# A change to a kernel

A Trainium2 kernel in Tile for eight cores. Each change is traced through the code before it is run; then its result is given, and at the end why.

## The inputs

From the reference program:

~~~python
D_MODEL = 1024
BATCH = 1
SEQ = 256
DEPTH = 2
N_MEM = 256
POOL_WINDOWS = (2, 4, 8, 16)
N_POOL_GROUPS = 4
POOL_WIDTH = D_MODEL // 2
POOL_GROUP = POOL_WIDTH // N_POOL_GROUPS
CONV_WIDTH = D_MODEL // 2
CONV_K = 3
N_XHEADS = 4
XHEAD_DIM = D_MODEL // N_XHEADS
D_FF = 2816
N_EXPERTS = 8
TOP_K = 2
D_FF_EXPERT = 3584
EPS = 1e-6
N_DENSE = (DEPTH + 1) // 2
N_MOE = DEPTH // 2
IN_WIDTH = POOL_WIDTH + 3 * CONV_WIDTH + 2 * D_MODEL
kernel_name = "hybrid_pool_shortconv_xattn_moe"
_drawn_inputs = setup_float32
def setup_float32(seed: int = 0) -> dict:
    key = jax.random.key(0)
    ks = jax.random.split(key, 32)
    f32 = jnp.float32
    def nrm(k, shape, fan_in):
        return jax.random.normal(k, shape, f32) * (fan_in ** -0.5)
    def gain(k, shape):
        return 1.0 + 0.05 * jax.random.normal(k, shape, f32)
    return {
        "x": jax.random.normal(ks[0], (BATCH, SEQ, D_MODEL), f32),
        "mem": jax.random.normal(ks[1], (BATCH, N_MEM, D_MODEL), f32),
        "g_mix": gain(ks[2], (DEPTH, D_MODEL)),
        "w_in": nrm(ks[3], (DEPTH, D_MODEL, IN_WIDTH), D_MODEL),
        "w_pool_group": nrm(ks[4], (DEPTH, N_POOL_GROUPS, POOL_GROUP, POOL_GROUP), POOL_GROUP),
        "pool_scale": gain(ks[5], (DEPTH, POOL_WIDTH)),
        "w_pool_out": nrm(ks[6], (DEPTH, POOL_WIDTH, D_MODEL), POOL_WIDTH),
        "conv_w": nrm(ks[7], (DEPTH, CONV_K, CONV_WIDTH), CONV_K),
        "w_conv_out": nrm(ks[8], (DEPTH, CONV_WIDTH, D_MODEL), CONV_WIDTH),
        "w_mix_out": nrm(ks[9], (DEPTH, D_MODEL, D_MODEL), D_MODEL),
        "g_xattn": gain(ks[10], (DEPTH, D_MODEL)),
        "g_mem": gain(ks[11], (DEPTH, D_MODEL)),
        "w_xq": nrm(ks[12], (DEPTH, D_MODEL, D_MODEL), D_MODEL),
        "w_xk": nrm(ks[13], (DEPTH, D_MODEL, D_MODEL), D_MODEL),
        "w_xv": nrm(ks[14], (DEPTH, D_MODEL, D_MODEL), D_MODEL),
        "w_xo": nrm(ks[15], (DEPTH, D_MODEL, D_MODEL), D_MODEL),
        "g_ffn": gain(ks[16], (DEPTH, D_MODEL)),
        "w_ff_gate": nrm(ks[17], (N_DENSE, D_MODEL, D_FF), D_MODEL),
        "w_ff_up": nrm(ks[18], (N_DENSE, D_MODEL, D_FF), D_MODEL),
        "w_ff_down": nrm(ks[19], (N_DENSE, D_FF, D_MODEL), D_FF),
        "w_router": nrm(ks[20], (N_MOE, D_MODEL, N_EXPERTS), D_MODEL),
        "w_e_gate": nrm(ks[21], (N_MOE, N_EXPERTS, D_MODEL, D_FF_EXPERT), D_MODEL),
        "w_e_up": nrm(ks[22], (N_MOE, N_EXPERTS, D_MODEL, D_FF_EXPERT), D_MODEL),
        "w_e_down": nrm(ks[23], (N_MOE, N_EXPERTS, D_FF_EXPERT, D_MODEL), D_FF_EXPERT),
        "g_final": gain(ks[24], (D_MODEL,)),
    }
def setup_float32(seed=0):
    import zlib
    import numpy as np
    out = dict(_drawn_inputs(seed))
    spreads = {}
    factors = {'g_xattn': 3.273, 'g_mem': 2.887}
    for name, (base, spread) in spreads.items():
        noise = np.random.default_rng([zlib.crc32(name.encode()), seed]).standard_normal(out[name].shape)
        drawn = base * np.exp(spread * noise) if base else spread * noise
        out[name] = __import__('jax').numpy.asarray(drawn.astype(out[name].dtype))
    for name, factor in factors.items():
        out[name] = (out[name] * factor).astype(out[name].dtype)
    return out
def setup_inputs():
    return {k: jnp.asarray(v).astype(jnp.bfloat16) for k, v in setup_float32(0).items()}
~~~

## The kernel

This version passes the check below. Parts that the changes do not touch are left out, as marked.

~~~python
import numpy as np
import ml_dtypes
import concourse.bass as bass
from concourse import mybir
BF = mybir.dt.bfloat16
F16 = mybir.dt.float16
F32 = mybir.dt.float32
I32 = mybir.dt.int32
ACT = mybir.ActivationFunctionType
ALU = mybir.AluOpType
AX = mybir.AxisListType
E8 = ("core_a", "core_b", "hbm")
EPS = 1e-6
CAPS = (88, 56, 56, 56)
ALL8 = [list(range(8))]
SBUF_BYTES = 212960
def input_shard_spec():
    return {
        "x": (None, None, E8),
        "g_mix": (None, E8),
        "g_xattn": (None, E8),
        "w_pool_out": (None, None, E8),
# ... lines 23 to 31 left out
        "w_ff_down": (None, E8, None),
        "w_router": (None, E8, None),
        "w_e_gate": (None, E8, None, None),
        "w_e_up": (None, E8, None, None),
        "w_e_down": (None, E8, None, None),
    }
def const_tables():
    bf = ml_dtypes.bfloat16
    ident = np.eye(128, dtype=np.float32)
    tri = (np.arange(128)[:, None] < np.arange(128)[None, :]).astype(np.float32)
    i = np.arange(128)
    gq = (i[:, None] % 32 == i[None, :] % 32).astype(np.float32)
    iota = np.broadcast_to(np.arange(256, dtype=np.float32), (128, 256))
    shared = np.concatenate([ident, tri, gq, iota], axis=1).astype(bf)
    band = np.zeros((8, 128, 2, 256), np.float32)
    t = np.arange(256)
    for r in range(8):
        w = 2 ** (r // 2 + 1)
        m = ((t[:, None] <= t[None, :]) & (t[:, None] > t[None, :] - w)) / np.minimum(t[None, :] + 1, w)
        m = m - np.eye(256)
        band[r] = m.reshape(2, 128, 256).transpose(1, 0, 2)
    own = np.full((8, 128, 2), -1.0, np.float32)
    onehot = np.zeros((8, 128, 8), np.float32)
    for r in range(8):
        for j in range(32):
            own[r, 32 * (r % 4) + j, r // 4] = 128 + j
        onehot[r, :, r] = 1.0
    row16 = np.broadcast_to((112.0 + i % 16)[None, :, None], (8, 128, 1))
    per = np.concatenate([band.reshape(8, 128, 512), own, onehot, row16], axis=2).astype(bf)
    return shared, per
class Packer:
    def __init__(self, pool):
        self.pool = pool
        self.used = []
        self.n = 0
        self.cache = {}
    def place(self, nbytes, p0, p1):
        nbytes = (nbytes + 31) // 32 * 32
        busy = sorted((o, o + s) for o, s, a, b in self.used if a <= p1 and b >= p0)
        off = 0
        for lo, hi in busy:
# ... lines 73 to 78 left out
    def tile(self, shape, dt, p0, p1, name, off=None):
# ... lines 80 to 86 left out
        return self.pool.tile(shape, dt, name=f"{name}_{self.n}", offset=off)
def kernel(tc, ins, outs):
    with tc.manual_schedule():
        kernel_body(tc, ins, outs)
def kernel_body(tc, ins, outs):
    nc = tc.nc
    V, S, G, PE = nc.vector, nc.scalar, nc.gpsimd, nc.tensor
    shared_np, per_np = const_tables()
    shared_d = nc.inline_tensor(shared_np, name="shared_tab")
    per_d = nc.inline_tensor(per_np, name="percore_tab")
    pid_s = nc.sync.partition_id()
    pid_pe = nc.tensor.partition_id()
    pid_v = nc.vector.partition_id()
    with tc.sbuf_pool(name="sb", bufs=1) as sb, tc.psum_pool(name="ps", bufs=7) as psp:
        pk = Packer(sb)
        T = pk.tile
        def bank(name, dt=F32):
            return psp.tile([128, 512 if dt == F32 else 1024], dt, name=name, tag="bank")
        def warm(n):
            wp = bank("warm_ps")
            for _ in range(n):
                PE.matmul(wp[:], wsrc[0][:, 0:128], wsrc[0][:, 0:512], start=True, stop=True)
        wrm = T([128, 512], BF, 0, 0, "wrm")
        G.memset(wrm[:], 0.0)
        wsrc = [wrm]
        def mm(out, lhsT, rhs, start, stop):
            return PE.matmul(out, lhsT, rhs, start=start, stop=stop)
        plan = [((2, "x"), 3), ((3, "x"), 3), ((4, "x"), 4), ((4, "c"), 3), ((4, "m"), 2), ((5, "x"), 3), ((5, "s"), 2), ((6, "k"), 23)]
        chunk_phase = [key[0] for key, n in plan for _ in range(n)]
        assert len(chunk_phase) == 43
        chunk_off = [pk.place(2048 if c in (38, 42) else 4096, ph, 9) for c, ph in enumerate(chunk_phase)]
        for nm, sz, p0 in (("eactm", 28 * 88 * 2, 7), ("eacto", 28 * 56 * 2, 7), ("opart", 4096, 6), ("hgm", 8 * 88 * 2, 6), ("hgo", 8 * 56 * 2, 6)):
            p1 = {"eactm": 9, "eacto": 9, "opart": 10, "hgm": 7, "hgo": 7}[nm]
# ... lines 120 to 125 left out
        gate = [None]
        def after(inst):
            gate[0] = inst
        def load(out, in_):
            i = nc.sync.dma_start(out=out, in_=in_)
            if gate[0] is not None:
                tc.add_manual_dep(i.ins, gate[0].ins.name, mybir.DependencyInfo(mybir.DependencyClass.Sync, mybir.DependencyReason.DATA), reason="pace")
                gate[0] = None
            return i
        def load_chunk():
            c = next_chunk[0]
            next_chunk[0] += 1
            if c < 28:
                i, w, src, nm = (c // 2, wgc, eg, "wg") if c % 2 == 0 else (c // 2, wuc, eu, "wu")
                w[i] = T([128, 8, 256], BF, 0, 0, f"{nm}{i}", off=chunk_off[c])
                load(w[i][:], src[:, :, 256 * i : 256 * i + 256])
            else:
                i = c - 28
                if i < 7:
                    nf, f0, nn, n0 = 4, 4 * i, 512, 0
                else:
                    j, f0, nn = (i - 7) % 4, 8 * ((i - 7) % 4), 256
                    nf, n0 = 8 if j < 3 else 4, 512 + 256 * ((i - 7) // 4)
                wdc[i] = T([128, nf, nn], BF, 0, 0, f"wd{i}", off=chunk_off[c])
                load(wdc[i][:], ed[:, f0 : f0 + nf, n0 : n0 + nn])
        def moe_loads(key):
            for k, n in plan:
                if k == key:
                    for _ in range(n):
                        load_chunk()
        xo = T([128, 2, 128], BF, 0, 0, "xo")
        nc.scalar.dma_start(out=xo[:], in_=ins["x"][0].rearrange("(p j) c -> p j c", j=2))
        tab = T([128, 640], BF, 0, 10, "tab")
        nc.scalar.dma_start(out=tab[:], in_=shared_d[:, :])
        ident, tri, gq, iota = tab[:, 0:128], tab[:, 128:256], tab[:, 256:384], tab[:, 384:640]
        gall_bf = T([128, 6], BF, 0, 6, "gall_bf")
        with nc.allow_non_contiguous_dma(reason="small vectors"):
            nc.scalar.dma_start(out=gall_bf[:, 0:2], in_=ins["g_mix"][:, :].rearrange("l p -> p l"))
        per = T([128, 523], BF, 0, 10, "per")
        band = per[:, 0:512].rearrange("p (a t) -> p a t", a=2)
        own_bf, onehot, row16 = per[:, 512:514], per[:, 514:522], per[:, 522:523]
        gme_bf = T([128, 2, 8], BF, 0, 4, "gme_bf")
        gf1_bf = T([128, 8], BF, 0, 10, "gf1_bf")
        psc_bf = T([128, 2, 4], BF, 0, 4, "psc_bf")
        cw_bf = T([128, 6], BF, 0, 4, "cw_bf")
        wr_bf = T([128, 8], BF, 0, 10, "wr_bf")
        gfin = T([128, 256], BF, 0, 10, "gfin")
        def win_load(l, w):
            src = ins["w_in"][l]
            a = src[:, 0:2048].rearrange("(p k) (s c) -> p k s c", k=8, s=4)
            b = src[:, 2048:4096].rearrange("(p k) (s c) -> p k s c", k=8, s=2)
            for s in (1, 3, 0, 2):
                load(w[:, :, 64 * s : 64 * s + 64], a[:, :, s, bass.ds(pid_s * 64, 64)])
            yield
            for s in range(2):
                load(w[:, :, 256 + 128 * s : 384 + 128 * s], b[:, :, s, bass.ds(pid_s * 128, 128)])
                yield
        win0 = T([128, 8, 512], BF, 0, 1, "win0")
        with nc.allow_non_contiguous_dma(reason="small vectors"):
            wl0 = win_load(0, win0)
            next(wl0)
            nc.scalar.dma_start(out=psc_bf[:], in_=ins["pool_scale"][:, :].rearrange("l (g p) -> p l g", p=128))
            nc.scalar.dma_start(out=cw_bf[64:128, :].rearrange("p (l k) -> p l k", l=2), in_=ins["conv_w"][:, :, :].rearrange("l k c -> c l k"))
        def small_vecs():
            with nc.allow_non_contiguous_dma(reason="small vectors"):
                load(gall_bf[:, 2:4], ins["g_xattn"][:, :].rearrange("l p -> p l"))
                load(gme_bf[:], ins["g_mem"][:, :].rearrange("l (p k) -> p l k", k=8))
                load(gall_bf[:, 4:6], ins["g_ffn"][:, bass.ds(pid_s * 128, 128)].rearrange("l p -> p l"))
        def late_vecs():
            with nc.allow_non_contiguous_dma(reason="small vectors"):
                load(gf1_bf[:], ins["g_ffn"][1].rearrange("(k p) -> p k", p=128))
                load(wr_bf[:], ins["w_router"][0])
                gf2 = ins["g_final"].rearrange("(o q f) -> o q f", o=1, q=4)
                for q in range(4):
                    load(gfin[32 * q : 32 * q + 32, :], gf2[0, q : q + 1].to_broadcast([32, 256]))
        ident16t = T([128, 128], F16, 0, 6, "ident16")
        V.tensor_copy(out=ident16t[:], in_=ident)
        ident16 = ident16t[:]
        ones = T([128, 128], BF, 0, 10, "ones")
        V.memset(ones[:], 1.0)
        mhalf2 = T([128, 2], F32, 0, 10, "mhalf2")
        G.memset(mhalf2[:], -0.5)
        onesf = T([128, 1], F32, 0, 10, "onesf")
        V.memset(onesf[:], 1.0)
        wpo, wcv, wmx, wgp = [], [], [], []
        def pool_load(l):
            d = T([128, 4, 128], BF, 0, 4, f"wgp{l}")
            load(d[:], ins["w_pool_group"][l].rearrange("g c d -> c g d"))
            a = T([128, 4, 128], BF, 0, 4, f"wpo{l}")
            load(a[:], ins["w_pool_out"][l].rearrange("(g p) c -> p g c", p=128))
            wpo.append(a), wgp.append(d)
        def conv_load(l):
            b = T([128, 4, 128], BF, 0, 4, f"wcv{l}")
            load(b[:], ins["w_conv_out"][l].rearrange("(p k) c -> p k c", k=4))
            wcv.append(b)
        def mix_load(l):
            c = T([128, 8, 128], BF, 0, 4, f"wmx{l}")
            load(c[:], ins["w_mix_out"][l].rearrange("(p k) c -> p k c", k=8))
            wmx.append(c)
# ... lines 225 to 229 left out
        def load_k(l):
            load(wk[l][:], ins["w_xk"][l].rearrange("(p k) c -> p k c", k=8))
        def load_q(l):
            load(wq[l][:], ins["w_xq"][l].rearrange("(p k) c -> p k c", k=8))
        def load_mem():
            load(mt0[:], ins["mem"][0].rearrange("(t p) d -> p t d", p=128))
        def load_vo():
            load(wv[:], ins["w_xv"][0].rearrange("(p k) c -> p k c", k=8))
            load(wo[:], ins["w_xo"][0].rearrange("(a p) n -> p a n", p=128))
        NS = 34
# ... lines 240 to 243 left out
        xT = [T([128, 8, 256], F16, 0, 5 + 5 * i, f"xT{i}") for i in range(2)]
# ... lines 245 to 249 left out
        bufs = [vwr, ag_p, ag_c, ag_m, xT[0], xT[1], sst[0], sst[1], ag_s, rcv, xl]
        with tc.collective(replica_groups=ALL8, shared_outs=[b[:] for b in bufs], sems=NS) as cc:
            sem_i = [0]
            def xchg(out, in_, acquire, **kw):
                s = cc.sems[sem_i[0]]
                sem_i[0] += 1
                inc = cc.remote_dma_broadcast_einops(out, in_, remote_sem=s, **kw)
                cc.wait_inc(s, inc, acquire=[acquire])
            def rstd_pow(out, ss):
                V.tensor_scalar(out, ss, 1.0 / 1024, EPS, op0=ALU.mult, op1=ALU.add)
                n = out.shape[-1]
                G.tensor_tensor(out=out, in0=out, in1=mhalf2[:, 0:n], op=ALU.pow)
            ghalf = T([128, 6], F32, 0, 6, "ghalf")
            gall = T([128, 6], F32, 0, 6, "gall")
            V.tensor_copy(out=gall[:, 0:2], in_=gall_bf[:, 0:2])
            xc = T([128, 256], F32, 0, 10, "xc")
            warm(7)
            pt = bank("xo_ps", BF)
            for j in range(2):
                PE.transpose(pt[:, 128 * j : 128 * j + 128], xo[:, j, :], ident)
            V.tensor_copy(out=xc[:].rearrange("c (p j) -> c j p", j=2), in_=pt[:, 0:256].rearrange("c (j p) -> c j p", j=2))
            xcg = T([128, 256], F32, 0, 5, "xcg")
            def pre_x(gcol):
                V.tensor_scalar(xcg[:], xc[:], gall[:, gcol : gcol + 1], None, op0=ALU.mult)
            def send_x(i, gcol, upd=None, half=False, mid=None):
                xb = T([128, 256], F16, 0, 5, "xb")
                sq = T([128, 256], BF, 0, 5, "sqx")
                sp = T([128, 2], F32, 0, 5, "sp")
                if upd is None:
                    V.tensor_scalar(xb[:], xc[:], gall[:, gcol : gcol + 1], None, op0=ALU.mult)
                else:
                    g = ghalf if half else gall
                    V.scalar_tensor_tensor(out=xb[:], in0=upd, scalar=g[:, gcol : gcol + 1], in1=xcg[:], op0=ALU.mult, op1=ALU.add)
                xchg(xT[i][:], xb[:], xT[i][:], repeat="R (a k) f -> S (R a) k f", sizes={"a": 16, "k": 8})
                if upd is not None:
                    V.scalar_tensor_tensor(out=xc[:], in0=upd, scalar=0.5 if half else 1.0, in1=xc[:], op0=ALU.mult, op1=ALU.add)
                if upd is None:
                    V.tensor_tensor(out=sq[:], in0=xc[:], in1=xc[:], op=ALU.mult)
                    warm(4)
                else:
                    S.activation(out=sq[:], in_=xc[:], func=ACT.Square)
                    mid() if mid else warm(3)
                ps = bank("ss_ps")
                for t in range(2):
                    mm(ps[:, t : t + 1], sq[:, 128 * t : 128 * t + 128], ones[:, 0:1], True, True)
                last = V.tensor_copy(out=sp[:], in_=ps[:, 0:2])
                xchg(sst[i][:], sp[:], sst[i][:], repeat="R p t -> S p R t")
                return last
            def norm_cols(i):
                rc = T([128, 2], F32, 0, 5, f"rc{i}")
                V.tensor_reduce(out=rc[:], in_=sst[i][:].rearrange("p r t -> p t r"), axis=AX.X, op=ALU.add)
                rstd_pow(rc[:], rc[:])
                return rc
            onesff = T([128, 128], F32, 0, 4, "onesff")
            V.memset(onesff[:], 1.0)
            def norm_diag(rc):
                dg = T([128, 2, 128], F32, 0, 4, "dg")
                for t in range(2):
                    V.tensor_scalar(dg[:, t, :], ident, rc[:, t : t + 1], None, op0=ALU.mult)
                return dg
            def norm_rows(dg, sq):
                prb = bank("rb_ps")
                for t in range(2):
                    mm(prb[:, 128 * t : 128 * t + 128], onesff[:], dg[:, t, :], True, True)
                rb = T([128, 256], F32, 0, 4, "rb")
                rb2 = T([128, 256], F32, 0, 4, "rb2")
                if sq:
                    S.activation(out=rb2[64:128, :], in_=prb[64:128, 0:256], func=ACT.Square)
                S.copy(out=rb[:], in_=prb[:, 0:256])
                return rb, rb2
            after(send_x(0, 0))
            load(per[:], per_d[bass.ds(pid_s, 1)].rearrange("o p f -> (o p) f"))
            next(wl0), next(wl0)
            pool_load(0)
            conv_load(0)
            small_vecs()
            Fp, dgc = [], []
            wgTs = [None, None]
            def prep_mix_a(l):
                wgT = T([128, 4, 128], F16, 0, 3, "wgT")
                pt = bank("wgT_ps", BF)
                for g in range(4):
                    PE.transpose(pt[:, 128 * g : 128 * g + 128], wgp[l][:, g, :], ident)
                V.tensor_tensor(out=wgT[:], in0=pt[:, 0:512].rearrange("p (g c) -> p g c", g=4), in1=psc_bf[:, l, :].unsqueeze(2).to_broadcast([128, 4, 128]), op=ALU.mult)
                wgTs[l] = wgT
            def prep_mix_b(l):
                pf = bank("F_ps")
                for g in range(4):
                    for k in range(4):
                        lhs = wgTs[l][:, g, :].rearrange("p (i k) -> p k i", k=4)[:, k, :]
                        mm(pf[32 * g : 32 * g + 32, 128 * k : 128 * k + 128], lhs, wpo[l][:, g, :], True, True)
                f = T([128, 4, 128], F16, 0, 4, f"F{l}")
                S.copy(out=f[:].rearrange("p k c -> p (k c)"), in_=pf[:])
                Fp.append(f)
            def prep_dgc(l):
                d = T([128, 3, 64], F16, 0, 4, f"dgc{l}")
                V.tensor_tensor(out=d[64:128], in0=ident[64:128, 64:128].unsqueeze(1).to_broadcast([64, 3, 64]), in1=cw_bf[64:128, 3 * l : 3 * l + 3].unsqueeze(2).to_broadcast([64, 3, 64]), op=ALU.mult)
                dgc.append(d)
            prep_dgc(0), prep_dgc(1)
            memT = T([128, 2, 8, 256], F16, 0, 4, "memT")
            Mt = [T([128, 8, 256], F16, 0, 5, f"M{l}") for l in range(2)]
            mss = T([128, 2], F32, 0, 1, "mss")
            mr = T([128, 2], F32, 0, 1, "mr")
            mj = T([128, 1024], BF, 0, 1, "mj")
            rbm = T([128, 256], F32, 0, 4, "rbm")
            memps = []
            gme = T([128, 2, 8], F32, 0, 4, "gme")
            def prep_mem_stats():
                for t in range(2):
                    S.activation(out=mj[:], in_=mt0[:, t, :], func=ACT.Square, accum_out=mss[:, t : t + 1])
            def prep_mem():
                for kh in range(2):
                    pt = bank("mT_ps", BF)
                    pv = pt[:].rearrange("p (k c) -> p k c", k=4)
                    memps.append(pv)
                    for k in range(4):
                        for t in range(2):
                            PE.transpose(pv[:, k, 128 * t : 128 * t + 128], mt0[:, t, :].rearrange("p (d k) -> p k d", k=8)[:, 4 * kh + k, :], ident)
                warm(4)
                V.tensor_tensor(out=memT[:, 0, 0:4, :], in0=memps[0], in1=gme_bf[:, 0, 0:4].unsqueeze(2).to_broadcast([128, 4, 256]), op=ALU.mult)
                for k in range(4):
                    S.activation(out=memT[:, 0, 4 + k, :], in_=memps[1][:, k, :], func=ACT.Copy, scale=gme[:, 0, 4 + k : 5 + k])
            def prep_mem_diag():
                rstd_pow(mr[:], mss[:])
                dg = T([128, 2, 128], F32, 0, 4, "dgm")
                for t in range(2):
                    V.tensor_scalar(dg[:, t, :], ident, mr[:, t : t + 1], None, op0=ALU.mult)
                return dg
            def prep_mem_rows(dg):
                prb = bank("rbm_ps")
                for t in range(2):
                    mm(prb[:, 128 * t : 128 * t + 128], onesff[:], dg[:, t, :], True, True)
                S.copy(out=rbm[:], in_=prb[:, 0:256])
            def prep_mem1():
                V.tensor_tensor(out=memT[:, 1, 0:4, :], in0=memps[0], in1=gme_bf[:, 1, 0:4].unsqueeze(2).to_broadcast([128, 4, 256]), op=ALU.mult)
                for k in range(4):
                    S.activation(out=memT[:, 1, 4 + k, :], in_=memps[1][:, k, :], func=ACT.Copy, scale=gme[:, 1, 4 + k : 5 + k])
# ... lines 387 to 397 left out
            def prep_k_mm(l):
                pt = bank("kT_ps")
                for c in range(2):
                    for k in range(8):
                        mm(pt[:, 256 * c : 256 * c + 256], wk[l][:, k, 128 * c : 128 * c + 128], memT[:, l, k, :], k == 0, k == 7)
                return pt
            def prep_k_ev(pt):
                V.tensor_tensor(out=kT[:], in0=pt[:].rearrange("p (c m) -> p c m", c=2), in1=rbm[:].unsqueeze(1).to_broadcast([128, 2, 256]), op=ALU.mult)
            def prep_M(l):
# ... lines 407 to 416 left out
            def prep_V():
                pt = bank("vT_ps")
                for c in range(2):
                    for k in range(8):
                        mm(pt[:, 256 * c : 256 * c + 256], wv[:, k, 128 * c : 128 * c + 128], memT[:, bass.ds(pid_pe % 2, 1), k, :].rearrange("p o m -> p (o m)"), k == 0, k == 7)
                vT = T([128, 2, 256], F16, 0, 2, "vT")
                V.tensor_tensor(out=vT[:], in0=pt[:].rearrange("p (c m) -> p c m", c=2), in1=rbm[:].unsqueeze(1).to_broadcast([128, 2, 256]), op=ALU.mult)
                return vT
# ... lines 425 to 437 left out
            def seq(*fs):
                def run(i):
                    after(i)
                    for f in fs:
                        f()
                return run
            hooks = {
                (1, "p"): lambda i: None,
                (1, "c"): seq(lambda: mix_load(0), load_mem, lambda: load_k(0)),
                (1, "m"): seq(lambda: load_q(0), lambda: load(wv[:], ins["w_xv"][0].rearrange("(p k) c -> p k c", k=8))),
                (2, "s"): lambda i: None,
                (3, "f"): seq(lambda: next(wl1), lambda: next(wl1), lambda: moe_loads((3, "f"))),
                (4, "p"): lambda i: None,
                (4, "c"): seq(lambda: moe_loads((4, "c"))),
                (4, "m"): seq(lambda: moe_loads((4, "m"))),
                (5, "s"): seq(lambda: moe_loads((5, "s"))),
            }
            def mixer(l, xt, ri, ph, win, nxt, fill_g=None, fill_c=None, fill_m=None, fill_x=None):
                rc = norm_cols(ri)
                dg = norm_diag(rc)
                hi = slice(64, 128)
                pc = bank("c_ps")
                pv = bank("v_ps")
                for dst, o, col in ((pc, 0, 64), (pv, 0, 192)):
                    for k in range(8):
                        mm(dst[hi, o : o + 256], win[:, k, col : col + 64], xt[:, k, :], k == 0, k == 7)
                c1 = T([128, 256], F32, ph, ph, "c1")
                S.copy(out=c1[hi, :], in_=pc[hi, 0:256])
                rb, rb2 = norm_rows(dg, True)
                pu = bank("u_ps")
                for t in range(2):
                    for k in range(8):
                        mm(pu[:, 64 * t : 64 * t + 64], xt[:, k, 128 * t : 128 * t + 128], win[:, k, 0:64], k == 0, k == 7)
                u = T([128, 2, 64], F16, ph, ph, "u")
                for t in range(2):
                    S.activation(out=u[:, t, :], in_=pu[:, 64 * t : 64 * t + 64], func=ACT.Copy, scale=rc[:, t : t + 1])
                V.tensor_tensor(out=c1[hi, :], in0=c1[hi, :], in1=pv[hi, 0:256], op=ALU.mult)
                zz = T([128, 258], F16, ph, ph, "zz")
                G.memset(zz[64:128, 0:2], 0.0)
                V.tensor_tensor(out=zz[hi, 2:258], in0=c1[hi, :], in1=rb2[hi, :], op=ALU.mult)
                for k in range(8):
                    mm(pc[hi, 256:512], win[:, k, 128:192], xt[:, k, :], k == 0, k == 7)
                pp = bank("p_ps")
                mm(pp[0:64, 0:256], u[:, 0, :], band[:, 0, :], True, False)
                mm(pp[0:64, 128:256], u[:, 1, :], band[:, 1, 128:256], False, True)
                pb = T([128, 256], F16, ph, ph, "pb")
                i_p = S.copy(out=pb[0:64, :], in_=pp[0:64, 0:256])
                xchg(ag_p[:], pb[0:64, :], ag_p[:], repeat="R (a k) f -> S (R a) k f", sizes={"a": 16, "k": 4})
                hooks[ph, "p"](i_p)
                b1 = T([128, 256], F32, ph, ph, "b1")
                V.tensor_tensor(out=b1[hi, :], in0=pc[hi, 256:512], in1=rb[hi, :], op=ALU.mult)
                po = bank("co_ps")
# ... lines 490 to 530 left out
                return send_x(*nxt, upd=px[:, 0:256], half=True, mid=fill_x)
            def attention(l, xt, ri, ph, fill_e=None, fill_s=None, rc=None):
                rc = rc or norm_cols(ri)
                st = T([128, 8], F32, ph, ph, "st")
# ... lines 535 to 564 left out
                return po[:, 0:256]
            def ffn(xt, ri, ph):
                dg = norm_diag(norm_cols(ri))
                act = T([128, 3, 256], BF, ph, ph, "act")
# ... lines 569 to 584 left out
                def fd(s2, i):
                    w = 128 if i < 2 else 96
                    for j in range(2):
                        s = 2 * s2 + j
                        mm(pds[s2][:, 256 * j : 256 * j + 256], wfd[0:w, i, 128 * s : 128 * s + 128], act[0:w, i, :], i == 0 and j == 0, i == 2 and j == 1)
# ... lines 590 to 599 left out
                xchg(rcv[:], part[:], rcv[:], rearrange="R p S f -> S p R f")
                hooks[ph, "f"](i_f)
                prep_mix_a(1)
                prep_mix_b(1)
                prep_k_ev(prep_k_mm(1))
                ps = bank("fs_ps")
                for r in range(8):
                    mm(ps[:, 0:256], ident, rcv[:, r, :], r == 0, r == 7)
                us = T([128, 256], F32, ph, ph, "us")
                V.tensor_tensor(out=us[:], in0=ps[:, 0:256], in1=rb[:], op=ALU.mult)
                return us[:]
            wsrc[0] = tab
            warm(6)
            def fill_c0():
                V.tensor_copy(out=gall[:, 2:6], in_=gall_bf[:, 2:6])
                V.tensor_scalar(ghalf[:, 2:4], gall[:, 2:4], 0.5, None, op0=ALU.mult)
                pre_x(2)
                V.tensor_copy(out=gme[:], in_=gme_bf[:])
                prep_mix_b(0)
            dgm, kps = [], []
            def fill_m0():
                prep_mem()
                dgm.append(prep_mem_diag())
            def fill_x0():
                prep_mem_rows(dgm[0])
                kps.append(prep_k_mm(0))
                prep_mem1()
            after(mixer(0, xT[0], 0, 1, win0, (1, 2), fill_g=lambda: prep_mix_a(0), fill_c=fill_c0, fill_m=fill_m0, fill_x=fill_x0))
            load(wo[:], ins["w_xo"][0].rearrange("(a p) n -> p a n", p=128))
            wfg = T([128, 8, 352], BF, 2, 3, "wfg")
            wfu = T([128, 8, 352], BF, 2, 3, "wfu")
            wfd = T([128, 3, 1024], BF, 2, 3, "wfd")
            load(wfg[:], ins["w_ff_gate"][0].rearrange("(p k) c -> p k c", k=8))
            load(wfu[:], ins["w_ff_up"][0].rearrange("(p k) c -> p k c", k=8))
            moe_loads((2, "x"))
            prep_k_ev(kps[0])
# ... lines 636 to 638 left out
            def send_vw(vT):
                after(prep_VW(vT))
                pre_x(4)
                load(wfd[:, 0:2, :], ins["w_ff_down"][0, 0:256, :].rearrange("(i p) n -> p i n", p=128))
                load(wfd[0:96, 2, :], ins["w_ff_down"][0, 256:352, :])
                moe_loads((2, "v"))
# ... lines 645 to 717 left out
            def late_routing():
                sm = T([128, 2, 6], F32, 6, 6, "sm")
                cnt = T([128, 1], I32, 6, 9, "cnt")
                pp = bank("cnt_ps")
                sel8 = T([128, 2, 8], BF, 6, 6, "sel8")
                V.tensor_tensor(out=sel8[:], in0=sl[:, :, 0:8], in1=top[:, :, 1:2].to_broadcast([128, 2, 8]), op=ALU.is_ge)
                mm(pp[:, 0:8], ones[:], sel8[:, 0, :], True, False)
                mm(pp[:, 0:8], ones[:], sel8[:, 1, :], False, True)
                cmax = T([128, 1], F32, 6, 6, "cmax")
                V.tensor_reduce(out=cmax[:], in_=pp[:, 0:8], axis=AX.X, op=ALU.max)
                V.tensor_copy(out=cnt[:], in_=cmax[:])
                V.tensor_tensor(out=sm[:, :, 0:1], in0=top[:, :, 1:2], in1=top[:, :, 0:1], op=ALU.subtract)
                V.tensor_tensor(out=sm[:, :, 1:2], in0=mye[:, :, 0:1], in1=top[:, :, 0:1], op=ALU.subtract)
                V.tensor_tensor(out=sm[:, :, 0:2], in0=sm[:, :, 0:2], in1=rs[:].unsqueeze(2).to_broadcast([128, 2, 2]), op=ALU.mult)
                S.activation(out=sm[:, :, 2:4], in_=sm[:, :, 0:2], func=ACT.Exp)
                V.tensor_scalar(sm[:, :, 4:5], sm[:, :, 2:3], 1.0, None, op0=ALU.add)
                V.reciprocal(out=sm[:, :, 5:6], in_=sm[:, :, 4:5])
                V.tensor_tensor(out=sm[:, :, 3:4], in0=sm[:, :, 3:4], in1=sm[:, :, 5:6], op=ALU.mult)
                V.tensor_tensor(out=sm[:, :, 3:4], in0=sm[:, :, 3:4], in1=selb[:].unsqueeze(2), op=ALU.mult)
                for t in range(2):
                    V.tensor_scalar(Pg[:, t, :], iota, pos[:, t : t + 1], sm[:, t, 3:4], op0=ALU.is_equal, op1=ALU.mult)
                    V.tensor_scalar(Psel[:, t, CAPS[0] :], iota[:, CAPS[0] :], pos[:, t : t + 1], srs[:, t : t + 1], op0=ALU.is_equal, op1=ALU.mult)
                return cnt
            gf1 = T([128, 8], F32, 6, 9, "gf1")
            V.tensor_copy(out=gf1[:], in_=gf1_bf[:])
            opart = T([128, 4, 2, 256], BF, 6, 10, "opart")
            cnt = []
            def gather(ip):
                n = CAPS[ip]
                o0 = sum(CAPS[:ip])
                sl_ = slice(o0, o0 + n)
                tag = "m" if ip == 0 else "o"
                hg = T([128, 8, n], F16, 6, 7, f"hg{tag}")
                for h in range(2):
                    pg = bank("hg_ps")
                    for j in range(4):
                        k = 4 * h + j
                        for t in range(2):
                            mm(pg[:, n * j : n * j + n], xkb[:, k, t, :], Psel[:, t, sl_], t == 0, t == 1)
                    V.tensor_tensor(out=hg[:, 4 * h : 4 * h + 4, :], in0=pg[:, 0 : 4 * n].rearrange("p (j n) -> p j n", j=4), in1=gf1[:, 4 * h : 4 * h + 4].unsqueeze(2).to_broadcast([128, 4, n]), op=ALU.mult)
                return hg
# ... lines 759 to 788 left out
            def down_mm(ip, q, act, py, fs):
                n = CAPS[ip]
                for f in fs:
                    if q < 2:
                        w = wdc[f // 4][:, f % 4, 256 * q : 256 * q + 256]
                    else:
                        w = wdc[7 + 4 * (q - 2) + f // 8][:, f % 8, :]
                    mm(py[0:n, 0:256], act[:, f, :], w, f == 0, f == 27)
            def down_y(ip, py):
                n = CAPS[ip]
                y = T([128, 256], BF, 9, 9, "yo")
                S.copy(out=y[0:n, :], in_=py[0:n, 0:256])
                return y
# ... lines 802 to 816 left out
                def ws(py, nb, f, w):
                    for b in range(nb):
                        mm(py[:, n * b : n * b + n], w[:, 128 * b : 128 * b + 128], act[:, f, :], f == 0 and b == 0, f == 27 and b == nb - 1)
                def flip(yT, nb, y):
                    pt = bank("yt_ps", BF)
                    for b in range(nb):
                        PE.transpose(pt[0:n, 128 * b : 128 * b + 128], yT[:, b, :], ident)
                    for b in range(0, nb, 2):
                        cp = S.copy if b == 0 else V.tensor_copy
                        cp(out=y[0:n, 128 * b : 128 * b + 256], in_=pt[0:n, 128 * b : 128 * b + 256])
# ... lines 827 to 853 left out
            def overflow(ip):
                hg = gather(ip)
                pgT = gate_rows(ip)
                act = gate_up(ip, hg)
                for q in range(4):
                    py = bank("y_ps")
                    down_mm(ip, q, act, py, range(28))
                    scatter(ip, q, down_y(ip, py), pgT)
            pgTm = []
            hg = gather(0)
            cnt.append(late_routing())
            ownv = T([128, 2], F32, 6, 9, "ownv")
            V.tensor_copy(out=ownv[:], in_=own_bf)
            ownsel = T([128, 2, 256], F16, 6, 9, "ownsel")
            for t in range(2):
                V.tensor_scalar(ownsel[:, t, :], iota, ownv[:, t : t + 1], None, op0=ALU.is_equal)
            gqf = T([128, 128], F32, 6, 10, "gqf")
            V.tensor_copy(out=gqf[:], in_=gq)
            def residual():
                pf = psp.tile([128, 512], F32, name="fin_ps", tag="fin", bufs=1)
                for q in range(4):
                    for t in range(2):
                        o = 32 * q
                        mm(pf[:, 0:256].rearrange("p (r c) -> p r c", r=2), ownsel[:, t, 128 - o : 256 - o], xkb[:, 2 * q : 2 * q + 2, t, :], q == 0 and t == 0, False)
                return pf
            def to_owners(q0, q1):
                xchg(rcq[:, q0:q1], opart[:, q0:q1], rcq[:, q0:q1], rearrange="R (S p) q t f -> S (R p) q t f")
            r16 = T([128, 1], F32, 6, 9, "r16")
            V.tensor_copy(out=r16[:], in_=row16)
            sum16 = T([128, 240], BF, 6, 10, "sum16")
            V.tensor_scalar(sum16[:], iota[:, 0:240], r16[:], None, op0=ALU.is_equal)
            epst = T([128, 1], F32, 6, 10, "epst")
            V.memset(epst[:], EPS)
            def sum_parts(pf, q0, q1):
                for q in range(q0, q1):
                    for t in range(2):
                        o = 112 - 32 * q - 16 * t
                        mm(pf[:, 0:256], sum16[:, o : o + 128], rcq[:, q, t, :], False, q == 3 and t == 1)
            def final_norm(pf, oall):
                fj = T([128, 256], F32, 9, 10, "fj")
# ... lines 894 to 911 left out
            def mid():
                pgTm.append(gate_rows(0))
                pfs.append(residual())
# ... lines 915 to 933 left out
~~~

## The check

Each version is built for the chip and then run in the instruction-level simulator with its race detector on. The run must end, and the outputs must be finite and agree with the reference within bounds. A version can fail by a data race, a semaphore race, a deadlock, NaN or inf, wrong values, a read of memory that it has not written, or a refusal by the build. The simulator fills memory that was never written with NaN and refuses most reads of bytes that still belong to an earlier tile. Tile gives a tile its slot at its first write; tiles of one tag take their slots in the order in which the code first writes them, while other ready work may be reordered; a deadlock over slots is found when the kernel is built.

## Change 1, to the kernel above

~~~diff
--- before.py
+++ after.py
@@ -35,30 +35,19 @@
         "w_e_up": (None, E8, None, None),
         "w_e_down": (None, E8, None, None),
     }
-def const_tables():
-    bf = ml_dtypes.bfloat16
-    ident = np.eye(128, dtype=np.float32)
-    tri = (np.arange(128)[:, None] < np.arange(128)[None, :]).astype(np.float32)
+def const_table():
     i = np.arange(128)
-    gq = (i[:, None] % 32 == i[None, :] % 32).astype(np.float32)
-    iota = np.broadcast_to(np.arange(256, dtype=np.float32), (128, 256))
-    shared = np.concatenate([ident, tri, gq, iota], axis=1).astype(bf)
-    band = np.zeros((8, 128, 2, 256), np.float32)
-    t = np.arange(256)
+    per = np.zeros((8, 128, 14), np.float32)
     for r in range(8):
-        w = 2 ** (r // 2 + 1)
-        m = ((t[:, None] <= t[None, :]) & (t[:, None] > t[None, :] - w)) / np.minimum(t[None, :] + 1, w)
-        m = m - np.eye(256)
-        band[r] = m.reshape(2, 128, 256).transpose(1, 0, 2)
-    own = np.full((8, 128, 2), -1.0, np.float32)
-    onehot = np.zeros((8, 128, 8), np.float32)
-    for r in range(8):
+        per[r, :, 0:2] = -1.0
         for j in range(32):
-            own[r, 32 * (r % 4) + j, r // 4] = 128 + j
-        onehot[r, :, r] = 1.0
-    row16 = np.broadcast_to((112.0 + i % 16)[None, :, None], (8, 128, 1))
-    per = np.concatenate([band.reshape(8, 128, 512), own, onehot, row16], axis=2).astype(bf)
-    return shared, per
+            per[r, 32 * (r % 4) + j, r // 4] = 128 + j
+        per[r, :, 2 + r] = 1.0
+        per[r, :, 10] = 112.0 + i % 16
+        per[r, :, 11] = i % 32
+        per[r, :, 12] = 2.0 ** (r // 2 + 1)
+        per[r, :, 13] = 0.5 ** (r // 2 + 1)
+    return per.astype(ml_dtypes.bfloat16)
 class Packer:
     def __init__(self, pool):
         self.pool = pool
@@ -91,9 +80,7 @@
 def kernel_body(tc, ins, outs):
     nc = tc.nc
     V, S, G, PE = nc.vector, nc.scalar, nc.gpsimd, nc.tensor
-    shared_np, per_np = const_tables()
-    shared_d = nc.inline_tensor(shared_np, name="shared_tab")
-    per_d = nc.inline_tensor(per_np, name="percore_tab")
+    per_d = nc.inline_tensor(const_table(), name="percore_tab")
     pid_s = nc.sync.partition_id()
     pid_pe = nc.tensor.partition_id()
     pid_v = nc.vector.partition_id()
@@ -107,7 +94,6 @@
             for _ in range(n):
                 PE.matmul(wp[:], wsrc[0][:, 0:128], wsrc[0][:, 0:512], start=True, stop=True)
         wrm = T([128, 512], BF, 0, 0, "wrm")
-        G.memset(wrm[:], 0.0)
         wsrc = [wrm]
         def mm(out, lhsT, rhs, start, stop):
             return PE.matmul(out, lhsT, rhs, start=start, stop=stop)
@@ -155,19 +141,27 @@
                         load_chunk()
         xo = T([128, 2, 128], BF, 0, 0, "xo")
         nc.scalar.dma_start(out=xo[:], in_=ins["x"][0].rearrange("(p j) c -> p j c", j=2))
+        dif = T([128, 256], F32, 0, 0, "dif")
+        G.iota(dif[:], pattern=[[1, 256]], base=0, channel_multiplier=-1, allow_small_or_imprecise_dtypes=True)
         tab = T([128, 640], BF, 0, 10, "tab")
-        nc.scalar.dma_start(out=tab[:], in_=shared_d[:, :])
         ident, tri, gq, iota = tab[:, 0:128], tab[:, 128:256], tab[:, 256:384], tab[:, 384:640]
+        G.iota(iota, pattern=[[1, 256]], base=0, channel_multiplier=0, allow_small_or_imprecise_dtypes=True)
+        col32 = T([128, 128], BF, 0, 0, "col32")
+        G.iota(col32[:], pattern=[[0, 4], [1, 32]], base=0, channel_multiplier=0, allow_small_or_imprecise_dtypes=True)
+        G.memset(wrm[:], 0.0)
         gall_bf = T([128, 6], BF, 0, 6, "gall_bf")
+        cw_bf = T([128, 6], BF, 0, 4, "cw_bf")
         with nc.allow_non_contiguous_dma(reason="small vectors"):
             nc.scalar.dma_start(out=gall_bf[:, 0:2], in_=ins["g_mix"][:, :].rearrange("l p -> p l"))
-        per = T([128, 523], BF, 0, 10, "per")
-        band = per[:, 0:512].rearrange("p (a t) -> p a t", a=2)
-        own_bf, onehot, row16 = per[:, 512:514], per[:, 514:522], per[:, 522:523]
+        per = T([128, 14], BF, 0, 10, "per")
+        vr = T([16, 128], BF, 0, 0, "vr")
+        perf = T([128, 14], F32, 0, 10, "perf")
+        own, onehot, row16 = perf[:, 0:2], perf[:, 2:10], perf[:, 10:11]
+        vec = T([128, 16], F32, 0, 10, "vec")
+        gf1 = vec[:, 8:16]
+        V.tensor_scalar(ident, dif[:, 0:128], 0.0, None, op0=ALU.is_equal)
+        bandt = T([128, 384], F16, 0, 4, "band")
         gme_bf = T([128, 2, 8], BF, 0, 4, "gme_bf")
-        gf1_bf = T([128, 8], BF, 0, 10, "gf1_bf")
-        psc_bf = T([128, 2, 4], BF, 0, 4, "psc_bf")
-        cw_bf = T([128, 6], BF, 0, 4, "cw_bf")
         wr_bf = T([128, 8], BF, 0, 10, "wr_bf")
         gfin = T([128, 256], BF, 0, 10, "gfin")
         def win_load(l, w):
@@ -184,16 +178,17 @@
         with nc.allow_non_contiguous_dma(reason="small vectors"):
             wl0 = win_load(0, win0)
             next(wl0)
-            nc.scalar.dma_start(out=psc_bf[:], in_=ins["pool_scale"][:, :].rearrange("l (g p) -> p l g", p=128))
             nc.scalar.dma_start(out=cw_bf[64:128, :].rearrange("p (l k) -> p l k", l=2), in_=ins["conv_w"][:, :, :].rearrange("l k c -> c l k"))
+            load(per[:], per_d[bass.ds(pid_s, 1)].rearrange("o p f -> (o p) f"))
+            load(vr[0:8, :], ins["pool_scale"][:, :].rearrange("l (g p) -> (l g) p", p=128))
+            load(vr[8:16, :], ins["g_ffn"][1].rearrange("(k p) -> k p", p=128))
         def small_vecs():
             with nc.allow_non_contiguous_dma(reason="small vectors"):
                 load(gall_bf[:, 2:4], ins["g_xattn"][:, :].rearrange("l p -> p l"))
+                load(gall_bf[:, 4:6], ins["g_ffn"][:, bass.ds(pid_s * 128, 128)].rearrange("l p -> p l"))
                 load(gme_bf[:], ins["g_mem"][:, :].rearrange("l (p k) -> p l k", k=8))
-                load(gall_bf[:, 4:6], ins["g_ffn"][:, bass.ds(pid_s * 128, 128)].rearrange("l p -> p l"))
         def late_vecs():
             with nc.allow_non_contiguous_dma(reason="small vectors"):
-                load(gf1_bf[:], ins["g_ffn"][1].rearrange("(k p) -> p k", p=128))
                 load(wr_bf[:], ins["w_router"][0])
                 gf2 = ins["g_final"].rearrange("(o q f) -> o q f", o=1, q=4)
                 for q in range(4):
@@ -263,11 +258,31 @@
             gall = T([128, 6], F32, 0, 6, "gall")
             V.tensor_copy(out=gall[:, 0:2], in_=gall_bf[:, 0:2])
             xc = T([128, 256], F32, 0, 10, "xc")
-            warm(7)
+            warm(3)
             pt = bank("xo_ps", BF)
             for j in range(2):
                 PE.transpose(pt[:, 128 * j : 128 * j + 128], xo[:, j, :], ident)
+            warm(5)
             V.tensor_copy(out=xc[:].rearrange("c (p j) -> c j p", j=2), in_=pt[:, 0:256].rearrange("c (j p) -> c j p", j=2))
+            def tables():
+                V.tensor_copy(out=perf[:], in_=per[:])
+                w, wi = perf[:, 12:13], perf[:, 13:14]
+                m = T([128, 256], F32, 0, 0, "bm")
+                V.tensor_scalar(m[:], dif[:], 0.0, wi, op0=ALU.is_ge, op1=ALU.mult)
+                V.scalar_tensor_tensor(out=m[:], in0=dif[:], scalar=w, in1=m[:], op0=ALU.is_lt, op1=ALU.mult)
+                V.tensor_tensor(out=bandt[:, 256:384], in0=m[:, 0:128], in1=ident, op=ALU.subtract)
+                inv = T([128, 16], F32, 0, 0, "inv")
+                V.tensor_scalar(inv[:], iota[:, 0:16], 1.0, w, op0=ALU.add, op1=ALU.min)
+                V.reciprocal(out=inv[:], in_=inv[:])
+                V.scalar_tensor_tensor(out=m[:, 0:16], in0=inv[:], scalar=w, in1=m[:, 0:16], op0=ALU.mult, op1=ALU.mult)
+                V.tensor_tensor(out=bandt[:, 0:128], in0=m[:, 0:128], in1=ident, op=ALU.subtract)
+                V.tensor_copy(out=bandt[:, 128:256], in_=m[:, 128:256])
+                pt = bank("vec_ps", BF)
+                PE.transpose(pt[:, 0:16], vr[:, :], tab[0:16, 0:16])
+                V.tensor_copy(out=vec[:], in_=pt[:, 0:16])
+            def tables2():
+                V.tensor_scalar(tri, dif[:, 0:128], 0.0, None, op0=ALU.is_gt)
+                V.tensor_scalar(gq, col32[:], perf[:, 11:12], None, op0=ALU.is_equal)
             xcg = T([128, 256], F32, 0, 5, "xcg")
             def pre_x(gcol):
                 V.tensor_scalar(xcg[:], xc[:], gall[:, gcol : gcol + 1], None, op0=ALU.mult)
@@ -285,7 +300,7 @@
                     V.scalar_tensor_tensor(out=xc[:], in0=upd, scalar=0.5 if half else 1.0, in1=xc[:], op0=ALU.mult, op1=ALU.add)
                 if upd is None:
                     V.tensor_tensor(out=sq[:], in0=xc[:], in1=xc[:], op=ALU.mult)
-                    warm(4)
+                    warm(1)
                 else:
                     S.activation(out=sq[:], in_=xc[:], func=ACT.Square)
                     mid() if mid else warm(3)
@@ -318,7 +333,7 @@
                 S.copy(out=rb[:], in_=prb[:, 0:256])
                 return rb, rb2
             after(send_x(0, 0))
-            load(per[:], per_d[bass.ds(pid_s, 1)].rearrange("o p f -> (o p) f"))
+            tables()
             next(wl0), next(wl0)
             pool_load(0)
             conv_load(0)
@@ -330,7 +345,7 @@
                 pt = bank("wgT_ps", BF)
                 for g in range(4):
                     PE.transpose(pt[:, 128 * g : 128 * g + 128], wgp[l][:, g, :], ident)
-                V.tensor_tensor(out=wgT[:], in0=pt[:, 0:512].rearrange("p (g c) -> p g c", g=4), in1=psc_bf[:, l, :].unsqueeze(2).to_broadcast([128, 4, 128]), op=ALU.mult)
+                V.tensor_tensor(out=wgT[:], in0=pt[:, 0:512].rearrange("p (g c) -> p g c", g=4), in1=vec[:, 4 * l : 4 * l + 4].unsqueeze(2).to_broadcast([128, 4, 128]), op=ALU.mult)
                 wgTs[l] = wgT
             def prep_mix_b(l):
                 pf = bank("F_ps")
@@ -478,8 +493,8 @@
                 for k in range(8):
                     mm(pc[hi, 256:512], win[:, k, 128:192], xt[:, k, :], k == 0, k == 7)
                 pp = bank("p_ps")
-                mm(pp[0:64, 0:256], u[:, 0, :], band[:, 0, :], True, False)
-                mm(pp[0:64, 128:256], u[:, 1, :], band[:, 1, 128:256], False, True)
+                mm(pp[0:64, 0:256], u[:, 0, :], bandt[:, 0:256], True, False)
+                mm(pp[0:64, 128:256], u[:, 1, :], bandt[:, 256:384], False, True)
                 pb = T([128, 256], F16, ph, ph, "pb")
                 i_p = S.copy(out=pb[0:64, :], in_=pp[0:64, 0:256])
                 xchg(ag_p[:], pb[0:64, :], ag_p[:], repeat="R (a k) f -> S (R a) k f", sizes={"a": 16, "k": 4})
@@ -619,6 +634,7 @@
             dgm, kps = [], []
             def fill_m0():
                 prep_mem()
+                tables2()
                 dgm.append(prep_mem_diag())
             def fill_x0():
                 prep_mem_rows(dgm[0])
@@ -738,8 +754,6 @@
                     V.tensor_scalar(Pg[:, t, :], iota, pos[:, t : t + 1], sm[:, t, 3:4], op0=ALU.is_equal, op1=ALU.mult)
                     V.tensor_scalar(Psel[:, t, CAPS[0] :], iota[:, CAPS[0] :], pos[:, t : t + 1], srs[:, t : t + 1], op0=ALU.is_equal, op1=ALU.mult)
                 return cnt
-            gf1 = T([128, 8], F32, 6, 9, "gf1")
-            V.tensor_copy(out=gf1[:], in_=gf1_bf[:])
             opart = T([128, 4, 2, 256], BF, 6, 10, "opart")
             cnt = []
             def gather(ip):
@@ -862,11 +876,9 @@
             pgTm = []
             hg = gather(0)
             cnt.append(late_routing())
-            ownv = T([128, 2], F32, 6, 9, "ownv")
-            V.tensor_copy(out=ownv[:], in_=own_bf)
             ownsel = T([128, 2, 256], F16, 6, 9, "ownsel")
             for t in range(2):
-                V.tensor_scalar(ownsel[:, t, :], iota, ownv[:, t : t + 1], None, op0=ALU.is_equal)
+                V.tensor_scalar(ownsel[:, t, :], iota, own[:, t : t + 1], None, op0=ALU.is_equal)
             gqf = T([128, 128], F32, 6, 10, "gqf")
             V.tensor_copy(out=gqf[:], in_=gq)
             def residual():
@@ -878,10 +890,8 @@
                 return pf
             def to_owners(q0, q1):
                 xchg(rcq[:, q0:q1], opart[:, q0:q1], rcq[:, q0:q1], rearrange="R (S p) q t f -> S (R p) q t f")
-            r16 = T([128, 1], F32, 6, 9, "r16")
-            V.tensor_copy(out=r16[:], in_=row16)
             sum16 = T([128, 240], BF, 6, 10, "sum16")
-            V.tensor_scalar(sum16[:], iota[:, 0:240], r16[:], None, op0=ALU.is_equal)
+            V.tensor_scalar(sum16[:], iota[:, 0:240], row16, None, op0=ALU.is_equal)
             epst = T([128, 1], F32, 6, 10, "epst")
             V.memset(epst[:], EPS)
             def sum_parts(pf, q0, q1):
~~~

### Trace

1. The hunks, in order.
 - `const_tables` becomes `const_table`: a per-core array [8,128,14].
 - `kernel_body`: `shared_d` is gone.
 - `G.memset(wrm[:], 0.0)` moves down.
 - New tiles: `dif` (phases 0 to 0), `col32` (0 to 0), `vr` (0 to 0), `perf`, `vec`, `bandt`. `tab` is no longer loaded; `iota` and `ident` are computed.
 - `psc_bf` and `gf1_bf` go; `vr` takes their two loads, and `per` loads earlier. The `small_vecs` order changes.
 - `warm` counts change, and `tables()` and `tables2()` are added.
 - `tables()` is called after `send_x(0, 0)`.
 - `vec` replaces `psc_bf`, `bandt` replaces `band`, and `tables2()` runs in `fill_m0`.
 - `gf1`, `ownv` and `r16` become views of `vec` and `perf`.

2. Constants. Column 11 is `i % 32`, column 12 is 2..16 and column 13 is 1/2..1/16, all exact in bf16. 128+j up to 159 and 112 + i%16 up to 127 are also exact. `own` is columns 0:2, `onehot` 2:10, `row16` 10:11, which agrees with the packing.

3. Band. `dif[p, x] = x - p`. `m = (dif >= 0) * (1/w)`, then `(dif < w) * m`. The old first block was mask / min(t+1, w) minus identity. For t < 16, `inv = 1/min(t+1, w)` and `m * w * inv` gives mask / min(t+1, w); for t >= 16 the divisor is w. The old second block at [128:256] has the same differences as the first at [0:128], with divisor w; `bandt[:, 256:384]` is taken before the correction of the first 16 columns. Correct. Old `band[:, 0, 128:256]` has no identity, and neither has `bandt[:, 128:256]`. The values close.

4. `vec`. `vr` rows 0 to 7 are (l g) of `pool_scale`, rows 8 to 15 are k of `g_ffn[1]`; both loads write all 16 rows. The transpose uses `tab[0:16, 0:16]`, a 16x16 identity written by `V.tensor_scalar(ident, ...)` before it. `vec[:, 4*l : 4*l+4]` and `vec[:, 8:16]` are then the right columns. `vec_ps` is a bf16 bank tile, evacuated at once. PSUM is read by V only. This closes.

5. `wrm`. Its memset is now behind three iotas on G, but still precedes `warm(3)` in the code, and the tile dependency orders it. `gall_bf[:, 4:6]` is only reordered.

6. Who writes `tab`? Formerly one DMA wrote all 640 columns. Now `ident` (0:128) is written by V and `iota` (384:640) by G, both early. `tri` (128:256) and `gq` (256:384) are written only in `tables2()`. Does anything read them sooner? `wsrc[0] = tab` followed by `warm(6)` stands before the call `mixer(0, ...)`, and `warm` issues `PE.matmul(wp[:], wsrc[0][:, 0:128], wsrc[0][:, 0:512], ...)`. Columns 128 to 383 of its moving operand have no writer yet; `tables2()` is reached only through `fill_m0`, inside that mixer. All six matmuls, first to last, read 256 unwritten columns. This is a read of never-written memory once the kernel runs, on every schedule. That the bank `warm_ps` is never evacuated does not remove the read.

7. Lifetimes of `dif` and `col32`. Both are declared for phases 0 to 0, yet `tables2()` reads `dif[:, 0:128]` and `col32[:]` in phase 1, from the filler of `mixer(0, xT[0], 0, 1, ...)`. Can a phase-1 tile take their bytes? `place` counts as busy only entries with `a <= p1 and b >= p0`, so an entry (0, 0) is not busy for a tile of phase 1.

8. Offsets, taking the search upward from `off = 0` through `busy` as its visible lines suggest (its loop body is left out). The printed chunk reservations begin at phase 2, so they do not block phase 0. `wrm` takes 0 to 1024, `xo` 1024 to 1536, `dif` 1536 to 2560, `col32` 2560 to 2816, `vr` 2816 to 3072. `win0` (0 to 1) needs 8192 bytes and goes to 3072 or above. In phase 1 the bytes 0 to 3072 are therefore free for tiles beginning in that phase.

9. The mixer at `ph` = 1 then places `c1` (1024 bytes) at 0 to 1024, `u` (256) at 1024 to 1280, and `zz` (258 * 2 = 516, rounded to 544) at 1280 to 1824. `zz` covers 1536 to 1824, which is `dif`. `pb` (512) follows at 1824 to 2336, also within `dif`. An unseen tile beginning in phase 1 could move these, but a tile put into that gap would itself press on the same phase-0 bytes.

10. What order results? `zz` is first written by `G.memset(zz[64:128, 0:2], 0.0)`, and V writes `zz[hi, 2:258]` next. Those bytes can be given to `zz` only when `dif` is released, after its last accessor. That accessor is `V.tensor_scalar(tri, dif[:, 0:128], ...)` in `tables2()`. No fill is called in the printed part of `mixer` down to `b1`, so `tables2()` comes later, among the left-out lines. Everything is under `tc.manual_schedule()`, and the V write of `zz` stands ahead of `tables2()` on V.

11. So the memset waits for the release of `dif`; the release waits for a V instruction; that instruction is behind V's write of `zz`, which waits for the memset's slot. `tc.manual_schedule()` keeps V's instructions in the order written, so V cannot pass its earlier instruction. The cycle closes on itself. A slot cycle is found when the kernel is built, before any matmul of step 6 executes.

12. Other places. `gq` and `tri` are read later, for routing and `gqf`, after `tables2()`. `perf` (0 to 10) and `vec` (0 to 10) outlive their readers. `bm` and `inv` are used only in `tables()`. The pointer scalars are F32 on all 128 partitions, beginning in quadrant 0 like the tensors. `cw_bf` moves up without a change of reader. Removing `shared_d` leaves no reader of it.

13. Weighing. Two faults stand. The read of unwritten `tri` and `gq` columns by `warm(6)` is certain once the kernel runs. The lifetime of `dif` clashes with `zz` under lowest-offset placement and makes a slot cycle, which the build meets first. The uncertainty is in the hidden body of `place` and in how an overlap at explicit offsets is enforced; if no cycle is found there, the unwritten read is next. The forecast is a deadlock at build.

Verdict before the run: it deadlocks (chance of passing: 3 in 100).

### Result

The version deadlocked.

~~~text
concourse.bass_interp.DeadlockException: Deadlock detected!
Tile zz_70_305 (needed by I-306, InstMemset from kernel.py::491) is waiting for a slot of tag 'offset=1280 bytes=544 bufs=1 align_bytes=32' of pool 'sb' (bufs=1); live tiles on the bytes of that tag's free slots: dif_3_111.
Tile pb_71_319 (needed by I-320, InstTensorCopy from kernel.py::499) is waiting for a slot of tag 'offset=1824 bytes=512 bufs=1 align_bytes=32' of pool 'sb' (bufs=1); live tiles on the bytes of that tag's free slots: dif_3_111.
If tiles on the same bytes must be live at the same time, give one of them other bytes, for example with offset= or a larger ring window.
Core 0, ins I-321, InstRemoteDMABroadcastHostgenTriggerAnt from kernel.py::251 deadlocked waiting for instruction I-320, InstTensorCopy from kernel.py::499 to complete in instruction I-321
Core 0, ins I-321, InstRemoteDMABroadcastHostgenTriggerAnt from kernel.py::251 deadlocked waiting for instruction I-306, InstMemset from kernel.py::491 to start in instruction I-321
Core 0, ins I-322, InstRemoteWaitInc from kernel.py::252 deadlocked waiting for instruction I-321, InstRemoteDMABroadcastHostgenTriggerAnt from kernel.py::251 to complete in instruction I-322
Core 0, ins I-324, InstTensorTensor from kernel.py::503 deadlocked waiting for instruction I-307, InstTensorTensor from kernel.py::492 to start in instruction I-324
Core 0, ins I-326, InstMatmult from kernel.py::99 deadlocked waiting for instruction I-307, InstTensorTensor from kernel.py::492 to complete in instruction I-326
Core 0, ins I-326, InstMatmult from kernel.py::99 deadlocked waiting for instruction I-306, InstMemset from kernel.py::491 to complete in instruction I-326
Core 0, ins I-327, InstMatmult from kernel.py::99 deadlocked waiting for instruction I-307, InstTensorTensor from kernel.py::492 to complete in instruction I-327
[cut]
~~~

## Trying a fix

Steps 7 to 11 found it: zz_70 at 1280 (544 bytes) and pb_71 at 1824 (512) wait for dif_3. Step 6's unwritten columns share the faulty line, `tables2()` in `fill_m0`. Calling it directly after `tables()` mends both, and `col32` too; longer lifetimes alone would leave `warm(6)` reading unwritten columns.

~~~diff
--- before.py
+++ after.py
@@ -335,4 +335,5 @@
             after(send_x(0, 0))
             tables()
+            tables2()
             next(wl0), next(wl0)
             pool_load(0)
@@ -635,5 +636,4 @@
             def fill_m0():
                 prep_mem()
-                tables2()
                 dgm.append(prep_mem_diag())
             def fill_x0():
~~~

The last readers of `dif` and `col32` now precede every tile of the phase 1 mixer on V, so `zz` and `pb` can get their bytes. All 640 columns of `tab` have writers before `warm(6)`. `perf` is written first, inside `tables()`, and no space total changes. The remaining risk is a fault that the deadlock hid, likely in a left-out reader of `onehot`, `own` or `gf1`, now float32 views. Chance of passing: 86 in 100.

The patched version passed the check.

The run confirms that with `tables2()` directly after `tables()` the build finds no slot cycle and the check passes; nothing was run on a chip. The patch cures the fault. It gives up computing `tri` and `gq` inside the mixer's filler. The same call directly before `wsrc[0] = tab` is another place the code shows. No run tested that place or the unwritten columns alone, so the read of them by `warm(6)` stays a reading of the code.

## Why change 1 failed

A tile placed by offset holds its bytes until its last use, whatever end phase it was declared with; the declared phases only tell `place` which bytes it may give out again. The rule comes from the code (the declared phases) and the message (the slot wait). A read that must come after a new owner's write, here because it stands later on the same engine, closes a cycle. The earlier kernel had neither `dif` nor `col32`: `tri` and `gq` came by DMA into `tab`, which also gave `warm(6)` written columns.

On a chip. The build stops while the instructions are being ordered, so no program exists and nothing reaches a chip.

The trace in hindsight. The forecast was right, by the real cause. Steps 7 to 11 decided it. Step 8's offsets for `col32` and `vr` hold too under that search, though it does not say why `tab`, placed before `col32`, leaves 2560 free: `tab` lasts to phase 10, so the chunk reservations, placed earlier from 0 upward and kept to phase 9, push it above their bytes. Step 8 guessed the hidden loop of `place`; the message settles it for `zz` and `pb`. Step 6, the read of unwritten `tri` and `gq` columns by `warm(6)`, was never reached by a run; the patched version lacks it, since `tables2()` now comes before `wsrc[0] = tab`.

To carry over. When a change moves a tile's last read into a later function, compare that read's phase with the end phase the tile was declared with. If later-phase tiles take its bytes and are written ahead of that read on the same engine under `tc.manual_schedule()`, or the read waits for such a write through other instructions, the build finds a slot cycle. When it also moves a write later, look for readers that now come before it.
